# A change to a kernel

A Trainium2 kernel in raw Bass. Each change is traced through the code before it is run; then its result is given, and at the end why.

## The inputs

From the reference program:

~~~python
D_MODEL = 1024
BATCH = 1
SEQ = 256
DEPTH = 1
GRID_W = 64
CTX_LEN = 256
A_HEADS = 8
A_HEAD_DIM = 64
D_A = A_HEADS * A_HEAD_DIM
LORA_W = 64
LORA_A = 64
LORA_G = 128
B_HEADS = 8
B_HEAD_DIM = 64
D_B = B_HEADS * B_HEAD_DIM
WIN_H = 8
WIN_W = 16
N_EXPERTS = 16
N_GROUPS = 4
EXPERTS_PER_GROUP = N_EXPERTS // N_GROUPS
TOP_K = 2
D_EXPERT = 512
RMS_EPS = 1e-6
GN_EPS = 64e-5
IN_SPLITS = (D_A, D_A, D_A, 2 * LORA_W, 2 * LORA_A, LORA_G, D_B, D_B, D_B, D_MODEL, D_MODEL)
IN_COLS = sum(IN_SPLITS)
IN_OFFSETS = tuple(int(o) for o in np.cumsum(IN_SPLITS)[:-1])
DEPTH_2 = 2
HEAD_DIM = 64
Q_BLOCK = 128
MIX_W = 256
N_BRANCH = 4
SB_HEADS = 4
NSA_HEADS = 4
NSA_GATES = 3
CMP_LEN = 32
CMP_STRIDE = 16
SEL_LEN = 64
SEL_TOPK = 16
WINDOW = 512
RET_HEADS = 4
RET_CHUNK = 128
GLA_HEADS = 4
GLA_DK = 32
GLA_DV = 64
GLA_LOWRANK = 16
GLA_TAU = 16.0
GLA_CHUNK = 64
PEER_HEADS = 8
N_KEYS = 128
N_EXPERTS_2 = N_KEYS * N_KEYS
PEER_TOPK = 16
PEER_QDIM = 256
PEER_BLOCK = 128
LN_EPS = 1e-5
def setup_inputs(seed=0):
    out = dict(first_inputs(seed))
    for name, value in second_inputs(seed + 1).items():
        if name != "x":
            out[name + "_2"] = value
    return out
def setup_inputs(seed=0):
    import zlib
    import numpy as np
    out = dict(_drawn_inputs(seed))
    spreads = {}
    factors = {'rw_w_lora_b': 4.612,
     'rw_k_a': 3.291,
     'rw_ln_g': 3.457,
     'rw_ln_b': 5.805,
     'na_q_g': 6.798,
     'na_k_g': 8.0,
     'na_rpb': 3.301,
     'nsa_cmp_pos_2': 5.32,
     'ret_gn_g_2': 26.851,
     'ret_gn_b_2': 25.591,
     'gla_w_alpha_2': 4.84,
     'gla_b_alpha_2': 8.0,
     'gla_norm_g_2': 24.931,
     'nsa_cmp_wk_2': 3.187}
    for name, (base, spread) in spreads.items():
        noise = np.random.default_rng([zlib.crc32(name.encode()), seed]).standard_normal(out[name].shape)
        drawn = base * np.exp(spread * noise) if base else spread * noise
        out[name] = jnp.asarray(drawn.astype(out[name].dtype))
    for name, factor in factors.items():
        out[name] = (out[name] * factor).astype(out[name].dtype)
    return out
~~~

## The kernel

This version passes the check below. Parts that the changes do not touch are left out, as marked.

~~~python
from contextlib import ExitStack
import numpy as np
import concourse.bass as bass
from concourse import mybir
F32 = mybir.dt.float32
F32R = mybir.dt.float32r
U32 = mybir.dt.uint32
I32 = mybir.dt.int32
ALU = mybir.AluOpType
ACT = mybir.ActivationFunctionType
AX = mybir.AxisListType.X
P = 128
# ... lines 13 to 23 left out
PAIRS = NH // 2
CH = 64
# ... lines 26 to 52 left out
        self.bank = [ctx.enter_context(nc.psum_tensor(f"bank{i}", [P, 512], F32)) for i in range(8)]
# ... lines 54 to 111 left out
    S = Stage(nc, name)
# ... lines 113 to 125 left out
    before = [max((i for i in range(j) if home[i] == home[j]), default=None) for j in range(len(jobs))]
# ... lines 127 to 354 left out
        S.link(dve, dve.scalar_tensor_tensor(out=gain[:, ks, :], in0=mod[:, KT + 2 * j:KT + 2 * j + 2, :], scalar=1.0,
                                             in1=C.v["norm1_g"][:, ks].unsqueeze(2).broadcast_to([P, 2, 2]),
                                             op0=ALU.add, op1=ALU.mult), "first_gain")
# ... lines 358 to 367 left out
    bank = C.bank
# ... lines 369 to 466 left out
    half = lambda i: slice(CH * i, CH * i + CH)
# ... lines 468 to 546 left out
def delta(C, Z, W, B):
    nc = C.nc
    STEPS = 4
    stages = [Stage(nc, f"delta{n}") for n in range(STEPS)]
    UN = 2 * NH
    SQ = 5
    CC = 2
    bank = C.bank
# ... lines 555 to 558 left out
    def lat(n, d):
        return slice(P * tile(n, d) - CTX, P * tile(n, d) - CTX + P)
    def half(i):
        return slice(CH * i, CH * i + CH)
    def cols(h):
        return slice(HD * h, HD * h + HD)
    def units(a, d):
        return a[:, d * NH:(d + 1) * NH]
    F = W["first"]
    qr, btok, ktok = F["qr"], B["btok"], B["ktok"]
    bb, kn = [F["bb"]] + 3 * [B["bb"]], [F["kn"]] + 3 * [B["kn"]]
    ein, eneg, tmp = F["ein"], F["eneg"], B["tmp"]
    X, MP, RQ, NT, FT, HB, ZT, SH = B["X"], B["MP"], B["RQ"], B["NT"], B["FT"], B["HB"], B["ZT"], B["SH"]
    V, yT = Z["v"], W["y"]
    groups = [(d, p) for d in range(2) for p in range(PAIRS)]
    NG = len(groups)
    quads = ((0, 0), (1, 1), (0, 1), (1, 0))
    def unit(d, p, i, c):
        return d * NH + 2 * p + (i ^ c)
    xbank = lambda d, q, j: bank[(2, 3, 0, 1)[2 * q + j]]
    mbank = lambda d, j: bank[6 - 2 * d + j]
    rbank = lambda s, b: bank[((0, 1, 2, 3, 4, 5, 0, 1), (4, 5, 0, 1, 2, 3, 4, 5), (4, 5, 0, 1, 2, 3, 4, 5))[s][b] if s < 3
                              else b]
    batch = lambda b: slice(2 * groups[b - b % 2][1] + groups[b][0] * NH + b % 2,
                            2 * groups[b - b % 2][1] + groups[b][0] * NH + b % 2 + 3, 2)
    def lies(i, s, c):
        return c ^ (i & (s - 1) & 1) if s else c
    tbank = lambda t: bank[(0, 1, 6, 7, 2, 3)[t]]
    gbank = lambda d: bank[2 + d]
    lbank = lambda d: bank[6 + d]
    turns = [(0, "b"), (0, "k"), (0, "q"), (1, "q"), (1, "b"), (1, "k")]
    token_turn = lambda d: turns.index((d, "b")) + 1
    now = lambda n, i: (2 * n + i) % 3
    chunk = lambda i, d: i if d == 0 else 1 - i
    with nc.Block() as block:
        @block.tensor
        def _(pe):
            def taken(n, s, b):
                if s < SQ:
                    pe.wait_ge(stages[n]["power"], s * NG + b + 1)
                pe.wait_ge(stages[n]["summed"], s * NG + b + 1)
            def project(n):
                S = stages[n]
                for d in range(2):
                    r = half(d)
                    pe.wait_ge(stages[n - 1]["masked"], 2)
                    product(pe, bank[6 + d][:, :], [(Z["lw"][r, tok(n, d)], W["wb"][r, :]),
                                                    (C.sq["ones"][r, :], W["w0"][r, :])]).then_inc(S["wl"], 1)
            def rates(n):
                S = stages[n]
                for d in range(2):
                    r = half(d)
                    taken(n - 1, 0, 3)
                    for p in range(PAIRS):
                        ins = product(pe, gbank(d)[:, p * P:(p + 1) * P],
                                      [(W["ab"][r, p * P:(p + 1) * P], Z["la"][r, tok(n, d)])])
                    ins.then_inc(S["al"], 1)
            def logs(n):
                S = stages[n]
                for d, side in enumerate(SIDES):
                    pe.wait_ge(S["sig"], d + 1)
                    pe.wait_ge(stages[n - 1]["w_out"], d + 1)
                    pe.wait_ge(stages[n - 1]["tok_q"], d + 1)
                    for p in range(PAIRS):
                        ins = pe.matmul(lbank(d)[:, p * P:(p + 1) * P], W["sig"][:, d, p * P:(p + 1) * P],
                                        C.sq[side + "_in"], start=True, stop=True)
                    ins.then_inc(S["logs"], 1)
            for step in range(STEPS):
                S = stages[step]
                latent = step >= 2
                last = step + 1 == STEPS
                for d in range(2):
                    if step:
                        pe.wait_ge(S["operands"], d + 1)
                    elif d:
                        pe.wait_ge(S["first"], 4)
                    if step and d:
                        if latent and step > 2:
                            pe.wait_ge(stages[step - 1]["y"], 2)
                        else:
                            pe.wait_ge(stages[step - 1]["hb"], 8)
                    for q in range(2):
                        if d:
                            pe.wait_ge(S["x"], 2 * q + 2)
# ... lines 643 to 649 stand in the diff
                                    at = (p % 2) * 256 + n * 128
                                    out = xbank(d, q, i ^ c)[half(c), at:at + 128]
                                    query = qr[half(i), d, p, :].rearrange("p (a c t) -> p a c t", a=2, c=CC)[:, :, c, :]
                                    if latent:
                                        pe.matmul(out.rearrange("p (a t) -> p a t", a=2), src[half(i), d, p, half(c)],
                                                  query, start=True, stop=True)
                                    else:
                                        pe.matmul(out[:, 0:CH], src[half(i), d, p, half(c)], query[:, 0, :],
                                                  start=True, stop=True)
                            for i, c in quads:
                                ins = pe.matmul(mbank(d, i ^ c)[half(c), p * CH:(p + 1) * CH], qr[half(i), d, p, half(c)],
                                                bb[step][half(i), d, p, half(c)], start=True, stop=True)
                        ins.then_inc(S["pairs"], 1)
                if not last:
                    project(step + 1)
                def products():
                    for d in range(2):
                        if not last:
                            pe.wait_ge(stages[step + 1]["sig"], d + 1)
                        for p in range(PAIRS):
                            for i, c in quads:
                                u = unit(d, p, i, c)
                                ins = pe.matmul(bank[6 + d][half(c), cols(u % NH)], X[half(c), u, 2, :],
                                                V[half(c), tile(step, d), cols(2 * p + i)], start=True, stop=True)
                        ins.then_inc(S["w"], 1)
                def turn_tokens():
                    for n, (d, what) in enumerate(turns):
                        pe.wait_ge(S["tails"], 2 * d + 2)
                        if n >= 4:
                            taken(step, 1, 5)
                        elif n >= 2:
                            pe.wait_ge(S["w_out"], n - 1)
                        else:
                            taken(step, 1, 3)
                        for p in range(PAIRS):
                            src = {"b": tmp[:, d, p, :], "k": eneg[:, d, p, :], "q": qr[:, d, p, 0:P]}[what]
                            ins = pe.transpose(tbank(n)[:, p * P:(p + 1) * P], src, C.sq["ident"])
                        ins.then_inc(S["turned"], 1)
                def emptied(s, b):
                    if s == 0:
                        if b == 7:
                            taken(step, 0, 1)
                    elif b == 7 and s < 3:
                        taken(step, s, 1)
                    elif s == 1:
                        if b < 5:
                            taken(step, 0, b + 4)
                        elif not last:
                            pe.wait_ge(stages[step + 1]["a"], 2)
                    elif s == 2:
                        if b == 1:
                            taken(step, 1, 7)
                        else:
                            pe.wait_ge(S["tok"], b - 1)
                    elif s == 3:
                        if b < 7:
                            taken(step, 2, b + 2)
                        else:
                            pe.wait_ge(S["w_out"], 2)
                            pe.wait_ge(S["tok_q"], 2)
                            if not last:
                                pe.wait_ge(stages[step + 1]["decays"], 4)
                def square_round(s, k):
                    powers = ([(1, 0, 0)] if s < SQ else []) + ([(0, 1, 1)] if s < SQ - 1 else []) + \
                             ([(2, 3, 2)] if s else [])
                    for q in range(2):
                        for left, right, at in powers:
                            for i in range(2):
                                u = groups[2 * k + q][0] * NH + 2 * groups[2 * k + q][1] + i
                                out = rbank(s, 2 * k + i)[:, q * 192 + at * CH:q * 192 + (at + 1) * CH]
                                for c in range(CC):
                                    h, to = half(lies(i, s, c)), half(lies(i, min(s + 1, SQ), c))
                                    part = lambda n: X[h, u, 0, :] if s == 0 and n == 1 else MP[h, u, n, :]
                                    ins = pe.matmul(out[to], part(left), part(right), start=True, stop=True)
                    ins.then_inc(S["round"], 1)
                for s in range(SQ + 1):
                    for k in range(NG // 2):
                        if s == 0:
                            pe.wait_ge(S["start"], groups[2 * k][0] + 1)
                            pe.wait_ge(S["x"], 8)
# ... lines 730 to 741 left out
                for b in range(4):
# ... lines 743 to 748 left out
                    for u in range(4 * b, 4 * b + 4):
                        for c in range(CC):
# ... lines 751 to 755 left out
                for d in range(2):
                    for p in range(PAIRS):
                        for i, c in quads:
# ... lines 759 to 762 left out
                for d in range(2):
                    for p in range(PAIRS):
                        for i, c in quads:
# ... lines 766 to 769 left out
                for d in range(2):
                    for p in range(PAIRS):
                        for i, c in quads:
# ... lines 773 to 793 left out
                if latent:
                    for d in range(2):
                        for p in range(PAIRS):
                            for i, c in quads:
# ... lines 798 to 802 left out
                if latent:
                    for d in range(2):
                        for p in range(PAIRS):
                            for i, c in quads:
# ... lines 807 to 812 left out
                    ins.then_inc(S["y_own"], 1)
                    pe.wait_ge(S["zt"], 4)
                    pe.wait_ge(S["hb"], 8)
                    for d in range(2):
                        pe.wait_ge(S["state"], d + 1)
                        for p in range(PAIRS):
                            for c in range(CC):
# ... lines 820 to 834 left out
        def _(pool):
# ... lines 836 to 838 left out
            for step in range(STEPS):
# ... lines 840 to 845 left out
                for d in range(2):
                    for c in range(CC):
# ... lines 848 to 858 left out
                        pool.wait_ge(S["turned"], token_turn(d))
                        for p in range(PAIRS):
                            pool.tensor_scalar(tmp[:, d, p, :], W["a"][:, d, p, :], C.v["k_a"][:, p:p + 1],
                                               C.v["one_minus_k_a"][:, p:p + 1], ALU.mult, ALU.add)\
                                .then_inc(after["rate"], 1)
                        pool.wait_ge(after["rate"], PAIRS * (d + 1))
                        pool.tensor_tensor(B["kn"][:, d, :, :], tmp[:, d, :, :], Z["k"][:, :, tok(step + 1, d)], ALU.mult)\
                            .then_inc(after["keys"], 1)
                if step < 2:
                    continue
                pool.wait_ge(S["operands"], 2)
                if step > 2:
                    pool.wait_ge(stages[step - 1]["y_state"], 2)
                pool.tensor_copy(ZT[:, :, :, :], qr[:, :, :, P:2 * P]).then_inc(S["queries"], 1)
        @block.scalar
        def _(act):
            def sigmoids(n):
                S = stages[n]
                for d in range(2):
                    act.wait_ge(S["wl"], d + 1)
                    act.activation(W["sig"][:, d, :], bank[6 + d][:, :], ACT.Sigmoid).then_inc(S["sig"], 1)
            def gains(n):
                S = stages[n]
                for d in range(2):
                    act.wait_ge(S["al"], d + 1)
                    if n > 1:
                        act.wait_ge(stages[n - 1]["operands"], d + 1)
                    for p in range(PAIRS):
                        ins = act.activation(W["a"][:, d, p, :], gbank(d)[:, p * P:(p + 1) * P], ACT.Sigmoid,
                                             bias=C.v["a0"][:, 4 * d + p:4 * d + p + 1])
                    ins.then_inc(S["a"], 1)
            def decays(n):
                S = stages[n]
                for d in range(2):
                    act.wait_ge(S["logs"], d + 1)
                    act.wait_ge(stages[n - 1]["whole"], 4)
                    for dst, scale in ((ein, 1.0), (eneg, -1.0)):
                        act.activation(dst[:, d, :, :].rearrange("p a c -> p (a c)"), lbank(d)[:, :], ACT.Exp,
                                       scale=scale).then_inc(S["decays"], 1)
            for step in range(STEPS):
                S = stages[step]
                latent = step >= 2
                last = step + 1 == STEPS
                if not last:
                    sigmoids(step + 1)
                for s in range(SQ):
                    to, of = (slice(0, 2), slice(0, 2)) if s < SQ - 1 else (slice(3, 4), slice(2, 3))
                    for b in range(NG):
                        act.wait_ge(S["round"], s * (NG // 2) + b // 2 + 1)
                        if b % 2:
                            act.wait_ge(S["summed"], s * NG + b)
                        act.activation(MP[:, batch(b), to, :], rbank(s, b)[:, 0:384]
                                       .rearrange("p (u a t) -> p u a t", u=2, a=3)[:, :, of, :], ACT.Copy)\
                           .then_inc(S["power"], 1)
                    if s == 2 and not last:
                        decays(step + 1)
                    if s == 0 and not last:
                        gains(step + 1)
                        if step:
                            act.wait_ge(stages[0]["table"], step)
                        act.activation(B["table"], C.eps[3], ACT.Exp).then_inc(stages[0]["table"], 1)
                    if s == 1:
                        for n, (d, what) in enumerate(turns):
                            if what != "q":
                                act.wait_ge(S["turned"], n + 1)
                                act.activation((btok if what == "b" else ktok)[:, d, :], tbank(n)[:, :], ACT.Copy)\
                                   .then_inc(S["tok"], 1)
                for b in range(1, NG, 2):
                    act.wait_ge(S["round"], SQ * (NG // 2) + b // 2 + 1)
                    act.activation(MP[:, batch(b), 3, :], rbank(SQ, b)[:, 0:384]
                                   .rearrange("p (u a t) -> p u a t", u=2, a=3)[:, :, 2, :], ACT.Copy).then_inc(S["power"], 1)
                for b in range(4):
                    act.wait_ge(S["solved"], b + 1)
                    act.activation(NT[:, 4 * b:4 * b + 4, :], bank[b][:, :].rearrange("p (u t) -> p u t", u=4), ACT.Copy,
                                   scale=-1.0).then_inc(S["nt"], 1)
                act.wait_ge(S["added"], 1)
                for i in range(2):
                    for d in range(2):
                        c, of = chunk(i, d), slice(d * 256, (d + 1) * 256)
                        for h in range(2):
                            act.activation(HB[half(h), c, of], bank[4 + (h ^ c)][half(h), of], ACT.Copy).then_inc(S["hb"], 1)
# ... lines 940 to 950 stand in the diff
                S = stages[n]
                parts = lambda a: a.rearrange("p a (c t) -> p a c t", c=CC)
                query, key, grown = parts(qr[:, d, :, 0:P]), parts(W["kk"][:, :, tok(n, d)]), parts(ein[:, d, :, :])
                edge, inner, outer = ((slice(0, 1), slice(1, CH), slice(0, CH - 1)) if d == 0 else
                                      (slice(CH - 1, CH), slice(0, CH - 1), slice(1, CH)))
                dve.wait_ge(S["decays"], 2 * d + 2)
                dve.wait_ge(stages[n - 1]["turned"], 6)
                dve.tensor_copy(query[:, :, :, edge], key[:, :, :, edge]).then_inc(S["made"], 1)
                dve.tensor_tensor(query[:, :, :, inner], key[:, :, :, inner], grown[:, :, :, outer], ALU.mult)\
                   .then_inc(S["made"], 1)
                if n >= 2:
                    if n > 2:
                        dve.wait_ge(stages[n - 1]["queries"], 1)
                    dve.tensor_tensor(qr[:, d, :, P:2 * P], Z["r"][:, :, lat(n, d)], ein[:, d, :, :], ALU.mult)\
                       .then_inc(S["made"], 1)
                dve.wait_ge(S["keys"], d + 3)
                dve.tensor_tensor(kn[n][:, d, :, :], kn[n][:, d, :, :], eneg[:, d, :, :], ALU.mult)\
                   .then_inc(S["made"], 1)
                dve.wait_ge(S["made"], (4 if n >= 2 else 3) * (d + 1))
                S.link(dve, dve.tensor_tensor(bb[n][:, d, :, :], bb[n][:, d, :, :], eneg[:, d, :, :], ALU.mult), "operands")
            first_operands(stages[0], dve, F, W["kk"], 1)
            for step in range(STEPS):
                S = stages[step]
                latent = step >= 2
                last = step + 1 == STEPS
                def whole(d):
                    return ein[:, d, :, CH - 1 if d == 0 else 0:P:CH]
                def tails(d):
                    decay = whole(d).unsqueeze(3).broadcast_to([P, PAIRS, CC, CH])
                    parts = lambda a: a[:, d, :, :].rearrange("p a (c t) -> p a c t", c=CC)
                    dve.tensor_tensor(parts(tmp), parts(bb[step]), decay, ALU.mult).then_inc(S["tails"], 1)
                    dve.tensor_tensor(parts(eneg), parts(kn[step]), decay, ALU.mult).then_inc(S["tails"], 1)
                w = 2 if latent else 1
                for d in range(2):
                    for q in range(2):
                        dve.wait_ge(S["pairs"], 2 * d + q + 1)
                        for j in range(2):
                            u = d * NH + 4 * q + j
                            dve.tensor_tensor(X[:, u:u + 3:2, :, :].rearrange("p u (n a) t -> p u n a t", n=2)[:, :, :, 0:w, :],
                                              xbank(d, q, j)[:, :].rearrange("p (u n a t) -> p u n a t", u=2, n=2, a=2)
                                              [:, :, :, 0:w, :],
                                              C.masks[:, 2 * d:2 * d + w, :].unsqueeze(1).unsqueeze(1)
                                              .broadcast_to([P, 2, 2, w, CH]), ALU.mult).then_inc(S["x"], 1)
                    for j in range(2):
                        dve.tensor_tensor(units(MP, d)[:, j::2, 0, :],
                                          mbank(d, j)[:, 0:256].rearrange("p (a t) -> p a t", a=PAIRS),
                                          C.masks[:, 2 * (1 - d), :].unsqueeze(1).broadcast_to([P, PAIRS, CH]), ALU.mult)\
                           .then_inc(S["masked"], 1)
                    dve.wait_ge(S["x"], 4 * d + 4)
                    dve.wait_ge(S["masked"], 2 * d + 2)
                    dve.tensor_tensor(units(MP, d)[:, :, 3, :], C.masks[:, 4, :].unsqueeze(1).broadcast_to([P, NH, CH]),
                                      units(X, d)[:, :, 0, :], ALU.subtract).then_inc(S["start"], 1)
                def advance_sums(s, b):
                    dve.wait_ge(S["round"], s * (NG // 2) + b // 2 + 1)
                    if s < SQ and b % 2 == 0:
                        dve.wait_ge(S["power"], s * NG + b + 1)
                    of = rbank(s, b)[:, 0:384].rearrange("p (u a t) -> p u a t", u=2, a=3)
                    if s == SQ:
                        ins = dve.tensor_copy(MP[:, batch(b), 3, :], of[:, :, 2, :])
                    elif s in (0, SQ - 1):
                        ins = dve.tensor_tensor(MP[:, batch(b), 2, :], of[:, :, 0, :],
                                                C.masks[:, 4, :].unsqueeze(1).broadcast_to([P, 2, CH]), ALU.add)
                    else:
                        ins = dve.tensor_tensor(MP[:, batch(b), 2:4, :], of[:, :, 0:3:2, :],
                                                C.masks[:, 4:6, :].unsqueeze(1).broadcast_to([P, 2, 2, CH]), ALU.add)
                    ins.then_inc(S["summed"], 1)
                def query_out(d, pieces):
                    n = turns.index((d, "q"))
                    dve.wait_ge(S["turned"], n + 1)
                    for j in pieces:
                        to = units(RQ, d)[:, :, 0:CH].rearrange("p (a j) t -> p a j t", j=2)[:, :, j, :]
                        of = tbank(n)[:, :].rearrange("p (a i c) -> p a i c", a=PAIRS, i=2)
                        dve.tensor_copy(to[half(0)], of[half(0), :, j, :])
                        ins = dve.tensor_copy(to[half(1)], of[half(1), :, 1 - j, :])
                    if j == 1:
                        ins.then_inc(S["tok_q"], 1)
                for b in range(NG):
                    advance_sums(0, b ^ 1)
                for d in range(2):
                    tails(d)
                if not step:
                    dve.wait_ge(S["tails"], 4)
                for d in range(2):
                    dve.wait_ge(S["w"], d + 1)
                    dve.tensor_copy(units(RQ, d)[:, :, CH:2 * CH], bank[6 + d][:, :].rearrange("p (h t) -> p h t", h=NH))\
                       .then_inc(S["w_out"], 1)
                dve.wait_ge(S["start"], 2)
                for s in range(1, SQ):
                    for b in range(NG):
                        advance_sums(s, b ^ 1)
                        if s == 2 and b in (1, 3):
                            query_out(1, [b // 2])
                    if s == 1:
                        query_out(0, [0, 1])
                for b in range(0, NG, 2):
                    advance_sums(SQ, b)
                if not last:
                    for d in range(2):
                        operands(step + 1, d)
                dve.wait_ge(S["factor"], 1)
                dve.wait_ge(S["whole"], 4)
                for i in range(2):
                    for d in range(2):
                        c = chunk(i, d)
                        for h in range(2):
                            f = FT[half(h), c, d, :, :].rearrange("p a t -> p (a t)")
                            dve.tensor_tensor(f, f, bank[6 + (h ^ c)][half(h), d * 256:(d + 1) * 256], ALU.add)\
                               .then_inc(S["ft"], 1)
                def state(i):
                    for d in range(2):
                        c = chunk(i, d)
                        dve.wait_ge(S["hb"], 4 * i + 4)
                        dve.wait_ge(S["advanced"], 2 * i + d + 1)
                        dve.tensor_tensor(SH[:, now(step, i + 1), d, :, :].rearrange("p a t -> p (a t)"), bank[d][:, 0:256],
                                          HB[:, c, d * 256:(d + 1) * 256], ALU.add).then_inc(S["state"], 1)
                state(0)
                if latent:
                    dve.wait_ge(S["z"], 1)
                    dve.wait_ge(S["queries"], 1)
                    for i, c in quads:
                        dve.tensor_tensor(ZT[half(i), :, :, half(c)], ZT[half(i), :, :, half(c)],
                                          bank[2 + (i ^ c)][half(i), :].rearrange("p (d a t) -> p d a t", d=2, a=PAIRS),
                                          ALU.add).then_inc(S["zt"], 1)
# ... lines 1074 to 1080 stand in the diff
                                          bank[4 + d][:, :].rearrange("p (a t) -> p a t", a=PAIRS), ALU.add)\
                           .then_inc(S["y"], 1)
                    dve.wait_ge(S["y"], 2)
        @block.gpsimd
        def _(pool):
            pool.wait_ge(stages[3]["pairs"], 1)
            pool.wait_ge(stages[3]["power"], 1)
            pool.wait_ge(stages[3]["masked"], 1)
            stages[0].close(C)
            stages[1].close(C)
            C.sweep()
    stages[2].close(C)
    stages[3].close(C)
def close(C, A, Z, y, ya, yb, gates, xT, mod, g2, h2, rw, router):
    nc = C.nc
    S = Stage(nc, "close")
    bank = C.bank
    PAIR = KT // 2
    two = lambda a, n: a[:, n:n + 2, :].rearrange("p a t -> p (a t)")
    gate = lambda i, b: two(gates, i * KT + 2 * b)
    work = gates[:, KT:2 * KT, :]
    rk, vT, sq = Z["q"], Z["kb"][:, 0:2, :], Z["kb"][:, 2:4, :]
    vT2 = vT.rearrange("p a (b c) -> p (a b) c", b=2)
    with ExitStack() as local:
        sb = lambda name, shape, dt=F32: local.enter_context(nc.sbuf_tensor(name, shape, dt))
        pick, back, root = sb("y_pick", [P, 12, ROWS1]), sb("y_back", [NH, PAIRS, P]), sb("y_root", [NH, SEQ])
        mh = sb("close_halves", [P, 2, KT, SEQ], F32R)
        apart = sb("close_apart", [P, 80])
        w2 = sb("close_weights", [P, 4, 2, TILE // 2], F32R)
        rstd, acc = sb("close_rstd", [P, SEQ]), sb("close_squares", [P, SEQ])
        proj = lambda i, m: C.ring[:, 2 * (1 - i) + m // 4, :].rearrange("p (k c) -> p k c", k=PAIRS)\
            [:, :, P * (m % 4):P * (m % 4) + P]
        out_tile = lambda n: C.ring[:, (4 + n) % RING, :]
        with nc.Block() as block:
            @block.sync
            def _(sp):
                for n in range(4):
                    sp.dma_start(C.ring[:, n, :], A["proj_ab"][(n + 2) % 4]).then_inc(S[f"proj{n}"], 16)
                    if not n:
                        for dst, src in ((pick[:, :, :], A["head_pick"]), (back[:, :, :], A["head_back"][0:NH, 0:PAIRS, :])):
                            sp.dma_start(dst, src).then_inc(S["small"], 16)
                for n in range(4):
                    if n >= 2:
                        sp.wait_ge(S["pair"], 2 * (n - 1))
                    sp.dma_start(out_tile(n), A["w_out"][n]).then_inc(S[f"out{n}"], 16)
                for dst, src in router:
                    sp.dma_start(dst, src).then_inc(S["router"], 16)
                sp.wait_ge(S["router"], 16 * len(router))
            @block.tensor
            def _(pe):
                for n in range(2):
                    pe.wait_ge(S["ya"], n + 1)
                    pe.matmul(bank[6 + n][:, :], C.sq["head_ones"], two(ya, 2 * n), start=True, stop=True)\
                      .then_inc(S["sum"], 1)
                pe.wait_ge(S["rk"], PAIRS)
                for n in range(2):
                    ins = pe.matmul(bank[4 + n][:, :], C.sq["head_ones"], two(rk, 2 * n), start=True, stop=True)
                ins.then_inc(S["rk_sum"], 1)
                def pair(i, b):
                    if b % 2 == 0:
                        pe.wait_ge(S[f"proj{2 * (1 - i) + b // 2}"], 16)
                    src = yb if i else ya
                    for m in (2 * b, 2 * b + 1):
                        w = proj(i, m)
                        ins = product(pe, bank[b % 2 if i else b][:, (m % 2) * SEQ:(m % 2) * SEQ + SEQ],
                                      [(w[:, k, :], src[:, k, :]) for k in range(PAIRS)])
                    ins.then_inc(S["pair"], 1)
                pe.wait_ge(S["v"], 2)
                pair(1, 0)
                pe.wait_ge(S["small"], 32)
                pe.wait_ge(S["squares"], 2)
                for p in range(PAIRS):
                    ins = pe.matmul(bank[6][0:NH, 0:SEQ], pick[:, p, 0:NH], sq[:, p // 2, (p % 2) * SEQ:(p % 2) * SEQ + SEQ],
                                    start=(p == 0), stop=(p == PAIRS - 1))
                ins.then_inc(S["square_sum"], 1)
                pair(1, 1)
                pe.wait_ge(S["inverse"], 1)
                for p in range(PAIRS):
                    ins = pe.matmul(bank[6 + p // 2][:, (p % 2) * SEQ:(p % 2) * SEQ + SEQ], back[:, p, :], root[:, :],
                                    start=True, stop=True)
# ... lines 1161 to 1322 left out
    S = Stage(nc, "na")
# ... lines 1324 to 1449 left out
    S = Stage(nc, "moe")
# ... lines 1451 to 1485 left out
        at = sb("r_at", [P, TT])
# ... lines 1487 to 1912 left out
def first_block(C, A, xT, consts):
    nc = C.nc
    with ExitStack() as outer:
# ... lines 1916 to 1927 left out
        with ExitStack() as mid:
# ... lines 1929 to 2067 left out
            with ExitStack() as local:
                sl = lambda name, shape: local.enter_context(nc.sbuf_tensor(name, shape, F32))
                W = {"kk": kk, "a": sl("w_a", [P, 2, PAIRS, P]), "sig": sl("w_sig", [P, 2, NH * HD]),
# ... lines 2071 to 2115 left out
    S = Stage(nc, f"mix{l_}")
# ... lines 2117 to 2133 left out
    bank = C.bank
# ... lines 2135 to 2138 left out
    half = lambda i: slice(CH * i, CH * i + CH)
# ... lines 2140 to 2823 left out
    S = Stage(nc, f"peer{l_}")
    NB = 4
    PAIR = KT // 2
    bank = C.bank
# ... lines 2828 to 2891 left out
        use = [place[:j + 1].count(place[j]) for j in range(ROWS)]
# ... lines 2893 to 3521 left out
def layer(C, A, l_, xT, E, out):
    nc = C.nc
    with ExitStack() as outer:
# ... lines 3525 to 3527 left out
        V = {name: v2[:, at:at + n] for name, (at, n) in VEC2_AT.items()}
# ... lines 3529 to 3555 left out
        for name, (at, n) in VEC_AT.items():
# ... lines 3557 to 3614 left out
    for name, (at, n) in VEC_AT.items():
# ... lines 3616 to 3700 left out
        for name, (at, n) in VEC2_AT.items():
# ... lines 3702 to 3717 left out
~~~

## The check

Each version is built for the chip and then run in the instruction-level simulator with its race detector on. The run must end, and the outputs must be finite and agree with the reference within bounds. A version can fail by a data race, a semaphore race, a deadlock, NaN or inf, wrong values, a read of memory that it has not written, or a refusal by the build. The simulator fills memory that was never written with NaN and refuses most reads of bytes that still belong to an earlier tile. The race detector takes semaphore waits and drains, with what follows from them, as order. Queue order serves between TensorE's matmuls and transposes, except in the row-tile case below; on another engine it does not order a compute instruction's write after an earlier compute instruction's read, whatever the distance. It also counts as data races, when nothing orders them, two engines on one PSUM bank and 32-partition quadrant, reads included; two matmuls from different row tiles of one tiling mode into one bank and quadrant; and two Pool instructions in which different Q7 cores both read or both write the same 16 partitions, the cores being counted from each operand's start partition. A wait on an engine's compute instruction covers its earlier compute instructions. Most reads of SBUF or PSUM bytes last written under another tensor's name are refused, padding included.

## Change 1, to the kernel above

~~~diff
--- before.py
+++ after.py
@@ -643,7 +643,8 @@
                         elif step and q:
                             pe.wait_ge(stages[step - 1]["state"], 4)
                         elif step > 2:
-                            pe.wait_ge(stages[step - 1]["y_own_out"], 8)
+                            pe.wait_ge(stages[step - 1]["y_own_out"], 4)
+                            pe.wait_ge(stages[step - 1]["y_own_second"], 4)
                         for p in range(2 * q, 2 * q + 2):
                             for n, src in enumerate((bb[step], kn[step])):
                                 for i, c in quads:
@@ -940,11 +941,10 @@
                 if latent:
                     act.wait_ge(S["y_own"], 1)
                     for i, c in quads:
-                        for d in range(2):
-                            at = lat(step, d).start + CH * c
-                            act.activation(yT[half(i), d, :, at:at + CH],
-                                           bank[6 + (i ^ c)][half(i), d * 256:(d + 1) * 256]
-                                           .rearrange("p (a t) -> p a t", a=PAIRS), ACT.Copy).then_inc(S["y_own_out"], 1)
+                        at = lat(step, 0).start + CH * c
+                        act.activation(yT[half(i), 0, :, at:at + CH],
+                                       bank[6 + (i ^ c)][half(i), 0:256]
+                                       .rearrange("p (a t) -> p a t", a=PAIRS), ACT.Copy).then_inc(S["y_own_out"], 1)
         @block.vector
         def _(dve):
             def operands(n, d):
@@ -1074,7 +1074,14 @@
                 state(1)
                 dve.wait_ge(S["state"], 4)
                 if latent:
-                    dve.wait_ge(S["y_own_out"], 8)
+                    dve.wait_ge(S["y_own"], 1)
+                    for i, c in quads:
+                        at = lat(step, 1).start + CH * c
+                        dve.tensor_copy(yT[half(i), 1, :, at:at + CH],
+                                        bank[6 + (i ^ c)][half(i), 256:512]
+                                        .rearrange("p (a t) -> p a t", a=PAIRS)).then_inc(S["y_own_second"], 1)
+                    dve.wait_ge(S["y_own_out"], 4)
+                    dve.wait_ge(S["y_own_second"], 4)
                     for d in range(2):
                         dve.wait_ge(S["y_state"], d + 1)
                         dve.tensor_tensor(yT[:, d, :, lat(step, d)], yT[:, d, :, lat(step, d)],
~~~

### Trace

1. The diff, hunk by hunk.
   - TensorE, `d = 0`, `q = 0`, `step > 2`: one wait on `stages[step - 1]["y_own_out"]` for 8 becomes two waits for 4, on `y_own_out` and on the new `y_own_second`.
   - ScalarE, `latent` block: the `for d in range(2)` loop goes. Only `d = 0` stays, reading columns 0:256 of `bank[6 + (i ^ c)]` into `yT[half(i), 0, ...]`. There are four increments in place of eight.
   - VectorE, after `state(1)`: a new wait on `y_own`, then four `tensor_copy` of columns 256:512 of the same banks into `yT[half(i), 1, ...]`, each incrementing `y_own_second`. Waits for `y_own_out` 4 and `y_own_second` 4 follow, then the old add of `bank[4 + d]`.

2. Counts of the two semaphores. `quads` has four entries. In step 2, ScalarE gives `y_own_out` 4 and VectorE gives `y_own_second` 4. Step 3 has a separate `Stage`, so its counts start apart. The TensorE waits in step 3 name `stages[2]` and ask for 4 and 4. The VectorE waits name the current `S` and ask for 4 and 4. Every printed wait can be met. Any other wait on `y_own_out` would lie in left-out lines.

3. Can TensorE's new wait close a cycle? At step 3 with `d = 0`, `q = 0`, TensorE needs the step-2 VectorE copies. Those need `stages[2]["y_own"]` 1, which TensorE incremented in step 2, and `state(1)`, which needs `hb` 8 and `advanced` 3 and 4, all from step 2. Nothing in that printed chain needs step 3 of TensorE. VectorE's `operands(3, d)` comes earlier in its program than the copies and waits on `decays`, `turned`, `queries`, `keys` and `made`. None of these comes from a step-3 matmul in the printed lines, so no deadlock shows.

4. Legality of the new copies. The source is one fp32 PSUM tensor, the destination is SBUF `yT`. VectorE may read PSUM and write SBUF. For `i = 0` the partitions are 0:64, for `i = 1` they are 64:128, the same for input and output. The source view is `[64, PAIRS, 64]`, and the target `yT[half(i), 1, :, at:at + CH]` has 64 columns, the shape the removed ScalarE call had for `d = 1`.

5. Target columns. `lat(step, 1).start + CH * c` is what the old loop computed for `d = 1`. The final add for `d = 1` reads `yT[:, 1, :, lat(step, 1)]`, all 128 columns and all partitions. The four quads fill halves (0,0), (1,1), (0,1), (1,0) of it, so all are written. The wait `dve.wait_ge(S["y_own_second"], 4)` stands before the add, so the same-engine read after write is ordered. The ScalarE half for `d = 0` is ordered by `y_own_out` 4. The values of `y` therefore stay as before.

6. Are the bank 6 and 7 contents complete when VectorE reads? TensorE's `ins.then_inc(S["y_own"], 1)` follows the matmuls, and MATMULs complete in program order. Both engines wait for that increment before reading. Read after write is closed.

7. Are the bank reads over before reuse? In step 3, `mbank(0, j)` is `bank[6 + j]`, and its first matmul follows the two waits of hunk 1. Those cover ScalarE's four reads and VectorE's four. This closes too.

8. Now the two readers against each other. For each quad the bank is `6 + (i ^ c)` and the partitions are `half(i)`:
   - (0,0): bank 6, partitions 0:64
   - (1,1): bank 6, partitions 64:128
   - (0,1): bank 7, partitions 0:64
   - (1,0): bank 7, partitions 64:128

   ScalarE reads columns 0:256 and VectorE columns 256:512 of each, in the same order. The bytes are disjoint, but bank and quadrants are the same: 64 partitions are two quadrants, so the first pair shares quadrants 0 and 1 of bank 6. The Trainium skill's PSUM page says that any two engines on one bank and quadrant at once collide, ScalarE reads with VectorE reads included, even at disjoint columns. The check counts such a pair as a data race when nothing orders it.

9. Does something order them? The question is whether VectorE's copies can come only after ScalarE's, or the reverse.
   - ScalarE's gate is `act.wait_ge(S["y_own"], 1)`, after its eight `hb` activations. It waits on nothing VectorE does in its copy block, since `y_own_second` appears in no ScalarE line printed.
   - VectorE's gate is `state(1)`, with `hb` 8, `advanced` 3 and 4, then `state` 4 and `y_own` 1. `hb` 8 covers ScalarE through its last `HB` activation, which is before its `y_own` wait. It covers none of the bank 6 and 7 reads.
   - `dve.wait_ge(S["y_own_out"], 4)`, the wait that would cover ScalarE's reads, stands after the four copies.

   In the earlier version that wait was at 8 and preceded only the adds on banks 4 and 5, with ScalarE the sole reader of banks 6 and 7 here.

10. One indirect path remains: a left-out TensorE line before the second `advanced` might wait on `y_own_out`. The printed TensorE lines after `y_own` wait on `zt`, `hb` and `state` only. `advanced` is read from `bank[d]`, banks 0 and 1. Lines 820 to 834 and 773 to 793 are not printed; no printed line supplies this order.

11. Other engines and removed waits. The removed `y_own_out` 8 covered both `d` halves; the two new waits replace it in both places. On VectorE, the copies' neighbours are `state(1)`, which reads `bank[d]` and writes `SH`, and the add on banks 4 and 5. Neither shares bytes with the copies except `yT`, closed in step 5.

12. Weighing. Counts, shapes, coverage and bank reuse hold, and no cycle appears. The fault is in step 2 of the loop, the first `latent` step: ScalarE and VectorE read banks 6 and 7 on the same quadrants with only the shared start `y_own` between them. The missing order does not depend on timing. The forecast is a data race, as a PSUM bank conflict between two readers; the only doubt is an unseen wait.

Verdict before the run: it fails with a data race (chance of passing: 4 in 100).

### Result

The version failed with a data race.

~~~text
PsumBankConflict: PSUM bank conflict (core 0): Activation READ(bank6) and the earlier DVE READ(bank6) both use PSUM bank 6, partitions 0-31, and nothing orders them: the earlier instruction is DVE instruction #562 and engine Activation is only synchronized with DVE instructions through #555.
Prior Instruction I-7930 : DVE TensorCopy wait:S[delta2_y_own]>=1 out=[dt.float32@z_vb_set+1152:[[2048, 64], [256, 4], [1, 64]]] in=[dt.float32@bank6_set+256:[[512, 64], [1, 256]]]  update:S[delta2_y_own_second]++1
Current Instruction I-7195 : ACT Activation wait:S[delta2_y_own]>=1 out=[dt.float32@z_vb_set:[[2048, 64], [256, 4], [1, 64]]] in=[dt.float32@bank6_set:[[512, 64], [1, 256]], 0, 1, 0] func=ActivationFunctionType.Copy  update:S[delta2_y_own_out]++1
~~~

## Trying a fix

Steps 8 and 9 found it: the current Activation read of bank6 columns 0:256 and the prior DVE copy #562 of columns 256:512 share partitions 0-31. Both wait only for delta2_y_own at 1, and Activation is synchronized with DVE only through #555, before that copy.

~~~diff
--- before.py
+++ after.py
@@ -1076,5 +1076,6 @@
                 if latent:
                     dve.wait_ge(S["y_own"], 1)
-                    for i, c in quads:
+                    for n, (i, c) in enumerate(quads):
+                        dve.wait_ge(S["y_own_out"], n + 1)
                         at = lat(step, 1).start + CH * c
                         dve.tensor_copy(yT[half(i), 1, :, at:at + CH],
~~~

VectorE copy n now follows ScalarE read n of the same bank and half. The four quads name four different pairs of bank and half, so later ScalarE reads cannot meet copy n. The counts 1 to 4 match the four increments, and ScalarE waits on no copy, so no cycle appears. Both steps 2 and 3 run this loop. The remaining risk is a fault hidden by the first, in unprinted uses of yT or of y_own_out. Chance of passing: 90 in 100.

The patched version passed the check.

The run confirms that the per-quad wait closes the race and that no second fault shows; the patched version was not run on a chip. The patch cures the fault and keeps the split, but gives up overlap of the two engines on one quad. The sentence of the try that both reads wait only for `delta2_y_own` at 1 is too strong: VectorE's copies also stand behind `dve.wait_ge(S["state"], 4)`, which orders none of ScalarE's `y_own_out` reads.

## Why change 1 failed

The rule that decides is the check's: two engines on one PSUM bank and 32-partition quadrant need an order between them, reads included, and disjoint columns do not help. Before the change, ScalarE alone read all eight pieces after `y_own`, and VectorE waited for `y_own_out` 8 before its adds. On a chip, the Trainium skill's PSUM page measured ScalarE-read with VectorE-read on one bank and quadrant raising an error and mostly returning wrong data; an overlap here would be harmful (not run).

The trace in hindsight. The forecast was right, and steps 8 and 9 decided it. Recounted: `y_own_out` 4 and `y_own_second` 4 per latent step, eight `hb` increments, `advanced` 3 and 4 in `state(1)`. Step 10 left open a wait among left-out lines; the message's "nothing orders them", with the DVE read as the earlier one, closes that for the named pair. The other three quads pair up the same way, so they likely conflicted too, though the message names only the first. The patched version keeps the four-and-four counts of steps 2 and 5, and its pass agrees with step 3's finding of no deadlock, which rested partly on left-out lines, since the call of `logs` is not printed.

To carry over. When a PSUM evacuation is split between ScalarE and VectorE, check that the split falls on different banks or 32-partition quadrants, or that a wait orders the two; splitting by columns of one bank leaves the conflict, even between reads.
